# A change to a kernel

A Trainium2 kernel in Tile. Each change is traced through the code before it is run; then its result is given, and at the end why.

## The inputs

From the reference program:

~~~python
D_MODEL = 2048
BATCH = 1
SEQ = 256
DEPTH = 1
S5_WIDTH = D_MODEL // 2
S5_GROUP = 16
S5_GROUPS = S5_WIDTH // S5_GROUP
S5_STATE = 64
S5_DT_MIN = 0.001
S5_DT_MAX = 0.1
DN_HEADS = 8
DN_DK = 128
DN_DV = 128
DN_QK_WIDTH = DN_HEADS * DN_DK
DN_V_WIDTH = DN_HEADS * DN_DV
DN_CONV = 4
DN_CHUNK = 64
DN_DT_MIN = 0.001
DN_DT_MAX = 0.1
FFN_DIM = 5632
FFN_CONV = 3
NORM_EPS = 1e-6
OFF_U = S5_WIDTH
OFF_QKV = OFF_U + 2 * DN_QK_WIDTH + DN_V_WIDTH
OFF_Z = OFF_QKV + DN_V_WIDTH
OFF_BETA = OFF_Z + DN_HEADS
OFF_ALPHA = OFF_BETA + DN_HEADS
OFF_GS = OFF_ALPHA + D_MODEL
N_IN = OFF_GS + D_MODEL
SPLITS = [OFF_U, OFF_QKV, OFF_Z, OFF_BETA, OFF_ALPHA, OFF_GS]
kernel_name = "hybrid_s5_gdn_convffn"
~~~

The reference program's inputs, by name, type and shape:

~~~text
x: float32 [1, 256, 2048]
mix_norm_w: float32 [1, 2048]
w_in: float32 [1, 2048, 9232]
s5_log_dt: float32 [1, 64]
s5_a_re: float32 [1, 64, 64]
s5_a_im: float32 [1, 64, 64]
s5_b_re: float32 [1, 64, 64, 16]
s5_b_im: float32 [1, 64, 64, 16]
s5_c_re: float32 [1, 64, 16, 64]
s5_c_im: float32 [1, 64, 16, 64]
s5_d: float32 [1, 1024]
s5_glu_w: float32 [1, 1024, 4096]
dn_conv_w: float32 [1, 4, 3072]
dn_a_log: float32 [1, 8]
dn_dt_bias: float32 [1, 8]
dn_norm_w: float32 [1, 128]
dn_proj_w: float32 [1, 1024, 2048]
w_out: float32 [1, 2048, 2048]
ffn_norm_w: float32 [1, 2048]
ffn_up: float32 [1, 2048, 11264]
ffn_conv_w: float32 [1, 3, 11264]
ffn_down: float32 [1, 5632, 2048]
final_norm_w: float32 [2048]
~~~

## The kernel

This version passes the check below. Parts that the changes do not touch are left out, as marked.

~~~python
import math
from contextlib import ExitStack
import numpy as np
import concourse.bass as bass
import concourse.tile as tile
from concourse import mybir
from concourse._compat import with_exitstack
F32 = mybir.dt.float32
F32R = mybir.dt.float32r
AF = mybir.ActivationFunctionType
ALU = mybir.AluOpType
AX = mybir.AxisListType
PSUM = bass.MemoryType.PSUM
T = 256
D = 2048
KD = D // 128
S5W = 1024
NCT = S5W // 128
NQ = 32
M2 = T // 2
H = 8
DK = 128
FF = 5632
NFF = FF // 128
EPS = 1e-6
MAGIC = 1.5 * 2.0 ** 23
TWO_PI = 2.0 * math.pi
C1 = 6.28125
C2 = 1015.0 / 524288.0
C3 = float(np.float32(TWO_PI - C1 - C2))
PI_IN = 3.1415925
TURN = 6.2831850
RATES = (1.7, 0.8, 1.2, 2.0)
EVAC = 2500
WARM = 8
NORM = (2.3, 2.3)
STEPS = (2, 3, 4)
_C = {}
def _consts():
    cols = []
    off = 0
    def add(name, a):
        nonlocal off
        _C[name] = (off, off + a.shape[1])
        off += a.shape[1]
        cols.append(a.astype(np.float32))
    p = np.arange(128)
    r = p % 64
    par = p // 64
    c = np.arange(64)
    same = par[:, None] == par[None, :]
    add("ident", np.eye(128))
    add("e4", (p % 32 == 0)[:, None])
    add("sel", (p[:, None] % 16 == np.arange(16)[None, :]) & (p[:, None] < 32))
    first = off
    add("pw", np.stack([np.full(128, 0.5)] * 4 + [np.full(128, -0.5)] * 4, 1))
    add("i2", (r[:, None] == c[None, :]))
    add("neg", np.where(c[None, :] >= r[:, None], 0.0, -1e30))
    add("m1", ((r[:, None] % 2 == 0) & (c[None, :] == r[:, None] + 1)))
    for b in (2, 4, 8, 16, 32):
        rb, cb = r[:, None] // b, c[None, :] // b
        add(f"m{b}", (rb % 2 == 1) & (cb == rb - 1))
    second = off
    add("tri", (p[:, None] <= p[None, :]) & same)
    add("suf", (p[:, None] > p[None, :]) & same)
    add("par0", np.repeat((par == 0)[:, None], 128, 1))
    add("par1", np.repeat((par == 1)[:, None], 128, 1))
    add("same", same)
    return first, second, np.ascontiguousarray(np.concatenate(cols, 1))
NCONST_A, NCONST_B, _CONST = _consts()
_W = (128, 9, 264, 96)
COLS = [(sum(_W[:i]), sum(_W[:i + 1])) for i in range(4)]
NCOL_A, NCOL_B, NCOL = (COLS[i][1] for i in (1, 2, 3))
def f32(ap):
    return ap.bitcast(F32)
@with_exitstack
def hybrid_trunk(ctx: ExitStack, tc: tile.TileContext, x, x_t, cols, s5_bc, w_in, s5_glu_w, dn_a_log, dn_dt_bias,
                 dn_proj_w, w_out, ffn_up, ffn_down, final_norm_w, consts, out):
    nc = tc.nc
    V, A, G, PE, SP = nc.vector, nc.scalar, nc.gpsimd, nc.tensor, nc.sync
    x, out = x[0], out[0]
    w_in, glu_w, dn_proj_w, w_out = w_in[0], s5_glu_w[0], dn_proj_w[0], w_out[0]
    ffn_up, ffn_down = ffn_up[0], ffn_down[0]
    base = ctx.enter_context(tc.tile_pool(name="base", bufs=1))
    wp = ctx.enter_context(tc.tile_pool(name="wp", bufs=2))
    ev = ctx.enter_context(tc.tile_pool(name="ev", bufs=2))
    pmm = ctx.enter_context(tc.tile_pool(name="pmm", bufs=4, space=PSUM))
    paux = ctx.enter_context(tc.tile_pool(name="paux", bufs=4, space=PSUM))
    def aux():
        return paux.tile([128, 512], F32, tag="aux", name="aux")
# ... lines 91 to 94 left out
    def load(w, kc, kk, c0, ncol):
        wr = wp.tile([128, kk, ncol], F32, tag="wr", name="wr", bufs=3)
        with tc.high_priority(offset=3000):
            SP.dma_start(wr, w[kc * 128:(kc + kk) * 128, c0:c0 + ncol].rearrange("(k p) c -> p k c", p=128))
        return wr
    def load_split(w, kc, kk, c0, ncol):
        wr = ahead.pop(0) if ahead else load(w, kc, kk, c0, ncol)
        parts = []
        hk = kk // 2
        for i in range(2):
# ... lines 105 to 107 left out
            wh = pool.tile([128, hk, ncol], F32R, tag="wh", name="wh", bufs=nb)
            wl = pool.tile([128, hk, ncol], F32R, tag="wl", name="wl", bufs=nb)
# ... lines 110 to 114 left out
    def bank():
        return pmm.tile([128, 512], F32, tag="mm", name="mm")
    def stream(w, kt, c0, ncol, acts, on_tile, first_ct=None, halves=True, bank=bank):
        nt = ncol // 128
        ct0 = c0 // 128 if first_ct is None else first_ct
        kk = min(kt, 1024 // ncol)
        ps = [bank() for _ in range(nt)]
        for kc in range(0, kt, kk):
            for k, (wh, wl) in enumerate(load_split(w, kc, kk, c0, ncol)):
                kg = kc + k
                first, last = kg == 0, kg == kt - 1
                for j in range(nt):
                    cs = slice(j * 128, (j + 1) * 128)
                    if halves:
                        PE.matmul(ps[j], wh[:, cs], acts[:, kg, :], start=first, stop=False)
                    else:
                        PE.matmul(ps[j][:, :T], wh[:, cs], acts[:, kg, :T], start=first, stop=False)
                        PE.matmul(ps[j][:, :T], wh[:, cs], acts[:, kg, T:], start=False, stop=False)
                    PE.matmul(ps[j][:, :T], wl[:, cs], acts[:, kg, :T], start=False, stop=last)
            yield
        for j in range(nt):
            on_tile(ct0 + j, ps[j])
    def stream_tok(w, kt, c0, acts, on_block, col0=None, tail=0):
        ps = [bank() for _ in range(2)]
        def mms(kc, wt, h):
            for k, (wh, wl) in enumerate(wt):
                kg = kc + k
                hi = acts[:, kg, 128 * h:128 * (h + 1)]
                lo = acts[:, kg, T + 128 * h:T + 128 * (h + 1)]
                PE.matmul(ps[h], hi, wh, start=(kg == 0), stop=False)
                PE.matmul(ps[h], hi, wl, start=False, stop=False)
                PE.matmul(ps[h], lo, wh, start=False, stop=(kg == kt - 1))
# ... lines 147 to 160 left out
    def evac(ps, dst):
        tmp = ev.tile([128, T], F32, tag="evt", name="evt")
        A.copy(tmp, ps[:, T:])
        V.tensor_tensor(dst, ps[:, :T], tmp, op=ALU.add)
    def split(src, hi, lo):
        A.copy(hi, src)
        V.tensor_tensor(lo, src, f32(hi), op=ALU.subtract)
    def chain(*gens):
        for g in gens:
            yield from g
    def blocks(w, kt, c0, c1, acts, on_tile, first_ct=None, halves=True):
        for c in range(c0, c1, 256):
            yield from stream(w, kt, c, 256, acts, on_tile,
                              None if first_ct is None else first_ct + (c - c0) // 128, halves)
    def blocks_tok(w, kt, c0, c1, acts, on_block):
        for c in range(c0, c1, 512):
            yield from stream_tok(w, kt, c, acts, on_block, c - c0)
    later = []
    def defer(steps, f):
        later.append([steps, f])
    def drive(main, aux_gen=None, rate=1.0):
        acc = 0.0
        for _ in main:
            due = [e for e in later if e[0] <= 1]
            later[:] = [[n - 1, f] for n, f in later if n > 1]
            for _, f in due:
                f()
            if aux_gen is not None:
                acc += rate
                while acc >= 1.0:
                    acc -= 1.0
                    next(aux_gen, None)
    def drain(gen):
        for _ in gen:
            pass
    pcol = base.tile([128, NCOL_B], F32, name="pcol")
    cmix, cd, cff = (pcol[:, a:b] for a, b in COLS[:3])
    cff = cff.rearrange("p (k c) -> p k c", k=3)
    cst = base.tile([128, NCONST_A], F32, name="cst")
    half_pi = base.tile([128, 1], F32, name="half_pi")
    mh = base.tile([128, 2], F32, name="mh")
    rs = base.tile([128, 2], F32, name="rs")
    rb = base.tile([128, T], F32, name="rb")
    hbuf = base.tile([128, KD, 2 * T], F32R, tag="h", name="h1")
    p1stack = ExitStack()
    p1 = p1stack.enter_context(tc.tile_pool(name="p1", bufs=1))
    xt = p1.tile([128, KD, T], F32, tag="g16a", name="xt")
    xv = x_t.rearrange("(k p) t -> p k t", p=128)
    def C(name):
        a, b = _C[name]
        return cst[:, a:b]
    ident = C("ident")
    V.memset(half_pi, math.pi / 2)
    V.memset(mh, -0.5)
    p2stack = ExitStack()
    p2 = p2stack.enter_context(tc.tile_pool(name="p2", bufs=1))
    kq = p2.tile([128, 2, 4, 4, 2, 64], F32, name="kq")
    vv = p2.tile([128, 4, 4, 2, 64], F32, name="vv")
    zt = p2.tile([128, 4, 4, 2, 64], F32, name="zt")
    ustack = ExitStack()
    u = ustack.enter_context(tc.tile_pool(name="up", bufs=1)).tile([128, NCT, 2, M2], F32, name="u")
    s5stack = ExitStack()
    s5 = s5stack.enter_context(tc.tile_pool(name="s5", bufs=1))
    prm = s5.tile([128, NCOL - NCOL_B], F32, name="prm")
    lr, li, ldt = prm[:, :32], prm[:, 32:64], prm[:, 64:96]
    with tc.high_priority(offset=10000):
        last = None
        def then(dst, src):
            nonlocal last
            if last is None:
                last = SP.dma_start(dst, src)
            else:
                with tc.issue_after(last.ins):
                    last = SP.dma_start(dst, src)
        def then_w(k, n=2):
            nonlocal last
            if n == 2:
                ahead.append(wp.tile([128, 2, 512], F32, tag="wr", name="wr", bufs=3))
            then(ahead[-1][:, k % 2:k % 2 + n], w_in[k * 128:(k + n) * 128, :512].rearrange("(k p) c -> p k c", p=128))
        ahead.append(wp.tile([128, 2, 512], F32, tag="wr", name="wr", bufs=3))
        then_w(0, 1)
        then(xt[:, 0:2], xv[:, 0:2])
        then(pcol[:, :NCOL_A], cols[:, :NCOL_A])
        then_w(1, 1)
        then(prm, cols[:, NCOL_B:])
        then(xt[:, 2:4], xv[:, 2:4])
        then_w(2)
        then(xt[:, 4:6], xv[:, 4:6])
        then_w(4)
        then(xt[:, 6:8], xv[:, 6:8])
        then_w(6)
        then(xt[:, 8:12], xv[:, 8:12])
        then_w(8)
        then(cst, consts[:, :NCONST_A])
        then(xt[:, 12:16], xv[:, 12:16])
        then(pcol[:, NCOL_A:], cols[:, NCOL_A:NCOL_B])
    scr0 = s5.tile([128, 4096], F32, tag="scr", name="scr0")
    pos = [0]
    def sl(n, *dims):
        a = scr0[:, pos[0]:pos[0] + n]
        pos[0] += n
        return a
    eb, dt, lrdt, mag, th = (sl(32) for _ in range(5))
    ones = zt.rearrange("p n h g s -> p (n h g s)")[:, :128]
# ... lines 265 to 269 left out
    G.tensor_tensor(dt, eb, ldt, op=ALU.pow)
    def split_x(k):
        w = cmix[:, 96 + k:97 + k]
        A.activation(hbuf[:, k, :T], xt[:, k], AF.Copy, scale=w)
        V.scalar_tensor_tensor(hbuf[:, k, T:], xt[:, k], w, f32(hbuf[:, k, :T]), op0=ALU.mult, op1=ALU.subtract)
    def warm_up():
        ps = aux()
        for _ in range(WARM):
            PE.matmul(ps[:, :128], ones, ones, start=True, stop=True)
    warm_up()
    def norm_x():
        ps = aux()
        for k in range(KD):
            split_x(k)
            if k % 2:
                A.activation(sqx[:, T * (k - 1):T * (k + 1)], xt[:, k - 1:k + 1].rearrange("p k t -> p (k t)"), AF.Square)
            if k % 4 == 3:
                for j in range(4):
                    PE.matmul(ps[32 * j:32 * j + 32, :T], ones[:, :32], sqx[:, T * (k - 3 + j):T * (k - 2 + j)], start=(k == 3),
                              stop=(k == KD - 1), skip_group_check=True, tile_position=(0, 32 * j))
            if k == 5:
                V.tensor_tensor(lrdt, lr, dt, op=ALU.mult)
                V.tensor_tensor(th, li, dt, op=ALU.mult)
                recent["mag"] = G.tensor_tensor(mag, eb, lrdt, op=ALU.pow)
            yield
        with tc.high_priority(offset=1000):
            V.tensor_copy(tot, ps[:, :T])
        ps = aux()
        for h in range(2):
            PE.matmul(ps[:, h:h + 1], tot[:, 128 * h:128 * (h + 1)], C("e4"), start=True, stop=True)
        with tc.high_priority(offset=1000):
            V.tensor_scalar(rs, ps[:, :2], 1.0 / D, EPS, op0=ALU.mult, op1=ALU.add)
            recent["rs"] = G.tensor_tensor(rs, rs, mh, op=ALU.pow)
        yield
        with tc.high_priority(offset=1000):
            for h in range(2):
                A.activation(dg0[:, 128 * h:128 * (h + 1)], ident, AF.Copy, scale=rs[:, h:h + 1])
        ps = aux()
        PE.matmul(ps[:, :T], ones, dg0, start=True, stop=True)
        recent["rb"] = A.copy(rb, ps[:, :T])
        while not waiting:
            yield
        for ct, ps in waiting:
            on_u(ct, ps)
        yield
    bx = s5.tile([128, NCT, 2, 2, 128], F32, name="bx")
    ct_ = s5.tile([128, 4, NCT, 128], F32, name="ct")
    ht = s5.tile([128, NCT, 128], F32, name="ht")
    lo_t = s5.tile([128, NQ, 16], F32, name="lo_t")
    hi_t = s5.tile([128, NQ, 8], F32, name="hi_t")
    col = s5.tile([128, 5, NQ], F32, name="col")
    us = s5.tile([128, NCT, 2, M2], F32, name="us")
    def s5_prep():
        bn = s5.tile([128, 2, NQ, 16], F32, tag="X", name="bn")
        SP.dma_start(bn.rearrange("p i q h -> p i (q h)"), s5_bc[:, :2])
        n0, hl, ll = sl(32), sl(32), sl(32)
        V.tensor_scalar(n0, th, 1.0 / TWO_PI, MAGIC, op0=ALU.mult, op1=ALU.add)
        V.tensor_scalar(n0, n0, MAGIC, None, op0=ALU.subtract)
        V.scalar_tensor_tensor(hl, n0, -C1, th, op0=ALU.mult, op1=ALU.add)
        V.scalar_tensor_tensor(hl, n0, -C2, hl, op0=ALU.mult, op1=ALU.add)
# ... lines 330 to 337 left out
        V.tensor_scalar(nk, nk, MAGIC, None, op0=ALU.subtract)
# ... lines 339 to 342 left out
        V.tensor_tensor(ang, hk, lk, op=ALU.add)
# ... lines 344 to 349 left out
        A.activation(cs, ab, AF.Sin, bias=half_pi, scale=-1.0)
# ... lines 351 to 373 left out
        V.tensor_tensor(den, lr, lr, op=ALU.mult)
        V.tensor_tensor(t0, li, li, op=ALU.mult)
        V.tensor_tensor(den, den, t0, op=ALU.add)
        V.reciprocal(den, den)
        yield
        V.tensor_tensor(cr, nr, lr, op=ALU.mult)
        V.tensor_tensor(t0, ai, li, op=ALU.mult)
        V.tensor_tensor(cr, cr, t0, op=ALU.add)
        V.tensor_tensor(cr, cr, den, op=ALU.mult)
        V.tensor_tensor(ci, ai, lr, op=ALU.mult)
        V.tensor_tensor(t0, nr, li, op=ALU.mult)
        V.tensor_tensor(ci, ci, t0, op=ALU.subtract)
        V.tensor_tensor(ci, ci, den, op=ALU.mult)
        yield
        t1 = s5.tile([128, NQ, 16], F32, tag="tmp", name="t1", bufs=2)
        t2 = s5.tile([128, NQ, 16], F32, tag="tmp", name="t2", bufs=2)
        def cmul(o, i, f_re, f_im):
            fr = f_re[:, :, None].to_broadcast([128, NQ, 16])
            fi = f_im[:, :, None].to_broadcast([128, NQ, 16])
            V.tensor_tensor(t1, i[0], fr, op=ALU.mult)
            V.tensor_tensor(t2, i[1], fi, op=ALU.mult)
            V.tensor_tensor(o[0], t1, t2, op=ALU.subtract)
            yield
            V.tensor_tensor(t1, i[0], fi, op=ALU.mult)
            V.tensor_tensor(t2, i[1], fr, op=ALU.mult)
            V.tensor_tensor(o[1], t1, t2, op=ALU.add)
            yield
# ... lines 401 to 404 left out
        bm = p1.tile([128, 2, NQ, 2, 2, 16], F32, tag="g16a", name="bm")
# ... lines 406 to 411 left out
        for _ in range(STEPS[0]):
# ... lines 413 to 422 left out
        cn = s5.tile([128, 2, NQ, 16], F32, tag="tab", name="cn")
# ... lines 424 to 431 left out
        for q0 in range(0, NQ, 16):
            q = slice(q0, q0 + 16)
            t1 = s5.tile([128, 16, 32], F32, tag="tmp", name="t1", bufs=2)
            t2 = s5.tile([128, 16, 32], F32, tag="tmp", name="t2", bufs=2)
# ... lines 436 to 446 left out
        ps = aux()
# ... lines 448 to 458 left out
    def s5_tile(c):
        scr = s5.tile([128, 4, 1024], F32, tag="scr", name="scr")
        av, bv, zv, wv = (scr[:, i, :].rearrange("p (q i m) -> p q i m", q=4, i=2) for i in range(4))
        tab = s5.tile([128, 2, 4, M2], F32, tag="tab", name="tab")
        tn = s5.tile([128, 4, 8, 16], F32, tag="tmp", name="tn", bufs=2)
        rn = s5.tile([128, 4, 8, 16], F32, tag="tmp", name="rn", bufs=2)
# ... lines 465 to 467 left out
        V.tensor_scalar(rn, tn, MAGIC, None, op0=ALU.add)
        V.scalar_tensor_tensor(tn, rn, MAGIC, tn, op0=ALU.subtract, op1=ALU.subtract)
# ... lines 470 to 493 left out
        X = s5.tile([128, 2, 4, M2 + 1], F32, tag="X", name="X")
# ... lines 495 to 502 left out
        ps = aux()
# ... lines 504 to 515 left out
    def s5_all():
        yield from s5_prep()
        for c in range(NCT):
            yield from s5_tile(c)
    def on_u(ct, ps):
        with tc.high_priority(offset=EVAC):
            V.tensor_tensor(u[:, ct].rearrange("p e m -> p m e"), ps[:, :T].rearrange("p (m e) -> p m e", e=2),
                            rb.rearrange("p (m e) -> p m e", e=2), op=ALU.mult)
        if ct % 4 == 3:
            cs = slice(ct - 3, ct + 1)
            for s in range(2):
                for b in range(2):
                    for e in range(2):
                        pr = 2 * s + b
                        G.dma_start(us[64 * b + 32 * e:64 * b + 32 * e + 32, cs, s, :], u[32 * pr:32 * pr + 32, cs, e, :])
    waiting = []
    def on_u_late(ct, ps):
        waiting.append((ct, ps))
    def chunked(t, hd):
        return t[:, :, hd % 4, hd // 4, :]
    def by_chunk(ap):
        return ap.rearrange("p (n s) -> p n s", n=4)
    def on_qkv(ct, ps):
        c = ct - 8
        pad = ev.tile([128, 3 + T], F32, tag="pad", name="pad")
        G.memset(pad[:, :3], 0.0)
        with tc.high_priority(offset=EVAC):
            V.tensor_tensor(pad[:, 3:], ps[:, :T], rb, op=ALU.mult)
        acc = ev.tile([128, T], F32, tag="cacc", name="cacc")
        A.activation(acc, pad[:, 3:], AF.Copy, scale=cmix[:, 72 + c:73 + c])
        for k in (2, 1, 0):
            V.scalar_tensor_tensor(acc, pad[:, k:k + T], cmix[:, 24 * k + c:24 * k + c + 1], acc, op0=ALU.mult, op1=ALU.add)
        A.activation(chunked(kq[:, 1 - c // 8] if c < 16 else vv, c % 8), by_chunk(acc), AF.Silu)
    def on_z(ct, ps):
        tmp = ev.tile([128, T], F32, tag="evt", name="evt")
        with tc.high_priority(offset=EVAC):
            V.tensor_tensor(tmp, ps[:, :T], rb, op=ALU.mult)
        A.activation(chunked(zt, ct - 32), by_chunk(tmp), AF.Silu)
    nx = norm_x()
    for _ in range(4):
        next(nx)
    s5g = chain(nx, s5_all())
    drive(stream(w_in, KD, 0, 512, hbuf, on_u_late, halves=False), nx, NORM[0])
    drive(stream(w_in, KD, 512, 256, hbuf, on_u, halves=False, bank=aux), nx, NORM[1])
    drain(nx)
    drive(stream(w_in, KD, 768, 256, hbuf, on_u, halves=False), s5g, RATES[0])
    drive(blocks(w_in, KD, 1024, 4096, hbuf, on_qkv, halves=False), s5g, RATES[1])
    drive(blocks(w_in, KD, 4096, 5120, hbuf, on_z, halves=False), s5g, RATES[2])
    g1 = p1.tile([128, 2, D], F32, tag="g16a", name="g1")
    def gate(dst):
        def f(c0, h, ps):
            recent["sig"] = A.activation(dst[:, h, c0:c0 + 512], ps, AF.Sigmoid, scale=rs[:, h:h + 1])
        return f
    drive(blocks_tok(w_in, KD, 5136, 7184, hbuf, gate(g1)), s5g, RATES[2])
    drain(s5g)
    s5stack.close()
    rstack = ExitStack()
    rp_ = rstack.enter_context(tc.tile_pool(name="rp", bufs=1, side="right"))
    ys5 = rp_.tile([128, NCT, 2 * T], F32R, name="ys5")
    ydn = rp_.tile([128, H, 2 * T], F32R, name="ydn")
    g2 = rp_.tile([128, 2, D], F32, name="g2")
    with tc.issue_after(recent["sig"].ins):
        for c in range(NCT):
            y = ev.tile([128, T], F32, tag="cacc", name="yg")
# ... lines 580 to 582 left out
    dn = p2stack.enter_context(tc.tile_pool(name="dn", bufs=1))
    gt = dn.tile([128, 16], F32, name="gt")
    bt = dn.tile([128, 16], F32, name="bt")
    eg = dn.tile([128, 4, 16], F32, name="eg")
    neg_eg = dn.tile([128, 16], F32, name="neg_eg")
    dtab = dn.tile([128, 16, 64], F32, name="dtab")
    st = dn.tile([128, 2, 4, 128], F32, name="st")
    cst2 = dn.tile([128, NCONST_B - NCONST_A], F32, name="cst2")
    sums = dn.tile([128, 4, 128], F32, tag="vn", name="sums")
    same = dn.tile([128, 128], F32, tag="sq", name="same", bufs=2)
    vec = dn.tile([128, 2, H], F32, name="vec")
    SP.dma_start(cst2, consts[:, NCONST_A:NCONST_B])
    SP.dma_start(sums.rearrange("p i n -> p (i n)"), consts[:, NCONST_B:NCONST_B + 512])
    SP.dma_start(same, consts[:, NCONST_B + 512:])
    SP.dma_start(vec[:, 0], dn_a_log[0:1].to_broadcast([128, H]))
    SP.dma_start(vec[:, 1], dn_dt_bias[0:1].to_broadcast([128, H]))
    def K(name):
        a, b = _C[name]
        return cst2[:, a - NCONST_A:b - NCONST_A]
    def stream_ba():
        ps = bank()
        wr = wp.tile([128, KD, 16], F32, tag="wr", name="wr", bufs=3)
        SP.dma_start(wr, w_in[:, 5120:5136].rearrange("(k p) c -> p k c", p=128))
        for kc in range(0, KD, 4):
            wb = wp.tile([128, 4, 128], F32R, tag="wh", name="wb", bufs=4)
            G.memset(f32(wb[:, :, 32:]), 0.0)
            split(wr[:, kc:kc + 4], wb[:, :, :16], wb[:, :, 16:32])
            for k in range(4):
                PE.matmul(ps, wb[:, k, :], hbuf[:, kc + k, :], start=(kc + k == 0), stop=(kc + k == KD - 1))
            yield
        recent["ba"] = ps
    def decays(ps):
        bap = ev.tile([128, T], F32, tag="cacc", name="bap")
        A.copy(bap[:32], ps[:32, T:])
        V.tensor_tensor(bap[:32], ps[:32, :T], bap[:32], op=ALU.add)
        V.tensor_tensor(bap[:32], bap[:32], rb[:32], op=ALU.mult)
        for _ in range(STEPS[1]):
            yield
        na = dn.tile([128, 1, H], F32, name="na")
        A.activation(na[:, 0], vec[:, 0], AF.Exp)
        pt = aux()
        for n in range(4):
            for g in range(2):
                PE.matmul(pt[64 * g:64 * g + 64, 16 * n:16 * (n + 1)], bap[:32, 64 * n:64 * n + 64], C("sel")[:32], start=True, stop=True)
        pv = pt[:, :64].rearrange("p (n s e) -> p n s e", n=4, s=2)
        w = dn.tile([128, 16, 4, H], F32, tag="o", name="w", bufs=2)
        xa, m, ab, e, s, s2, p, t, b = (w[:, i] for i in range(9))
        A.activation(b, pv[:, :, 0, :], AF.Exp, scale=-1.0)
        V.tensor_scalar(b, b, 1.0, None, op0=ALU.add)
        V.tensor_tensor(xa, pv[:, :, 1, :], vec[:, 1:2].to_broadcast([128, 4, H]), op=ALU.add)
        V.tensor_scalar(m, xa, 0.0, None, op0=ALU.max)
        V.scalar_tensor_tensor(ab, xa, -1.0, xa, op0=ALU.mult, op1=ALU.max)
        A.activation(e, ab, AF.Exp, scale=-1.0)
        V.tensor_scalar(t, e, 2.0, None, op0=ALU.add)
        V.reciprocal(t, t)
        V.tensor_tensor(s, e, t, op=ALU.mult)
        V.tensor_tensor(s2, s, s, op=ALU.mult)
# ... lines 640 to 642 left out
        V.scalar_tensor_tensor(p, p, 1.0, s, op0=ALU.add, op1=ALU.mult)
        V.scalar_tensor_tensor(m, p, 2.0, m, op0=ALU.mult, op1=ALU.add)
        g4, b4 = (a.rearrange("p (n h) -> p n h", n=4) for a in (gt, bt))
        for g in range(2):
            r, hs = slice(64 * g, 64 * g + 64), slice(4 * g, 4 * g + 4)
            V.reciprocal(b4[r], b[r, :, hs])
            V.scalar_tensor_tensor(g4[r], m[r, :, hs], -1.0, na[r, :, hs].to_broadcast([64, 4, 4]), op0=ALU.mult, op1=ALU.mult)
        for _ in range(STEPS[2]):
            yield
        pc = aux()
        for i in range(4):
            PE.matmul(pc[:, 16 * i:16 * (i + 1)], sums[:, i, :], gt, start=True, stop=True)
        gc = dn.tile([128, 16], F32, name="gc")
        A.activation(eg.rearrange("p i n -> p (i n)"), pc[:, :64], AF.Exp)
        V.tensor_copy(gc, pc[:, :16])
        V.tensor_scalar(neg_eg, eg[:, 0], -1.0, None, op0=ALU.mult)
        for q in range(2):
            gb = gc[:, 8 * q:8 * q + 8, None].to_broadcast([128, 8, 64])
            dg = dn.tile([128, 8, 64], F32, tag="vs", name="dg", bufs=2)
            V.tensor_tensor(dg, K("i2")[:, None, :].to_broadcast([128, 8, 64]), gb, op=ALU.mult)
            yield
            pd = aux()
            PE.matmul(pd, same, dg.rearrange("p h c -> p (h c)"), start=True, stop=True)
            t = dn.tile([128, 8, 64], F32, tag="o", name="t", bufs=2)
            V.tensor_tensor(t, pd.rearrange("p (h c) -> p h c", h=8), gb, op=ALU.subtract)
            V.tensor_tensor(t, t, K("neg")[:, None, :].to_broadcast([128, 8, 64]), op=ALU.add)
            A.activation(dtab[:, 8 * q:8 * q + 8], t, AF.Exp)
    def h4(ap):
        return ap.rearrange("p (h c) -> p h c", h=4)
    def bc4(ap, n):
        return ap[:, :, None].to_broadcast([ap.shape[0], 4, n])
    def cat(ap):
        return ap.rearrange("p h c -> p (h c)")
    held = {}
    def dn_pre(n):
        i4 = slice(4 * n, 4 * n + 4)
        sm = dn.tile([128, 6, 8], F32, tag="sm", name="sm", bufs=4)
        ssq, rp, brk, f_ = (sm[:, i] for i in range(4))
        ke = dn.tile([128, 4, 128], F32, tag="ke", name="ke", bufs=3)
        for i in range(2):
            ps = aux()
            for h in range(4):
                PE.transpose(ps[:, 128 * h:128 * (h + 1)], kq[:, i, n, h].rearrange("p g s -> p (g s)"), ident)
            sq = dn.tile([128, 128], F32, tag="sq", name="sq", bufs=2)
            for h in range(4):
                A.activation(sq, ps[:, 128 * h:128 * (h + 1)], AF.Square, accum_out=ssq[:, 4 * i + h:4 * i + h + 1])
            if i == 0:
                V.tensor_tensor(ke, h4(ps), bc4(eg[:, 1, i4], 128), op=ALU.mult)
            yield
        V.tensor_scalar(ssq, ssq, EPS, None, op0=ALU.add)
# ... lines 693 to 695 left out
        yield
        ps = aux()
        for h in range(4):
            for g in range(2):
                PE.matmul(ps[64 * g:64 * g + 64, 128 * h:128 * (h + 1)], kq[:, 0, n, h, g], kq[:, :, n, h, g],
                          start=True, stop=True)
        par = n % 2
        tm = dn.tile([128, 4, 64], F32, tag=f"tm{par}", name="tm")
        at = dn.tile([128, 4, 64], F32, tag="at", name="at", bufs=3)
        xm = dn.tile([128, 4, 64], F32, tag="xm", name="xm", bufs=3)
        nm = dn.tile([128, 4, 64], F32, tag=f"nm{par}", name="nm")
        pm = dn.tile([128, 4, 64], F32, tag=f"pm{par}", name="pm")
        psv = ps.rearrange("p (h i s) -> p h i s", h=4, i=2)
        V.tensor_tensor(tm, dtab[:, i4], bc4(brk[:, :4], 64), op=ALU.mult)
        V.tensor_tensor(tm, psv[:, :, 0], tm, op=ALU.mult)
        V.tensor_tensor(at, psv[:, :, 1], dtab[:, i4], op=ALU.mult)
        yield
        def cb(name):
            return K(name)[:, None, :].to_broadcast([128, 4, 64])
        def mm(lhs, rhs):
            ps = aux()
            for h in range(4):
                for g in range(2):
                    r = slice(64 * g, 64 * g + 64)
                    PE.matmul(ps[r, 64 * h:64 * (h + 1)], lhs[r, h, :], rhs[r, h, :], start=True, stop=True)
            return h4(ps[:, :256])
        V.tensor_tensor(xm, tm, cb("m1"), op=ALU.mult)
        V.tensor_tensor(xm, cb("i2"), xm, op=ALU.subtract)
        V.transpose(cat(nm), cat(xm))
        yield
        for b in (2, 4, 8, 16, 32):
            V.tensor_tensor(pm, mm(tm, nm), cb(f"m{b}"), op=ALU.mult)
            yield
            if b < 32:
                V.tensor_tensor(nm, nm, mm(xm, pm), op=ALU.subtract)
                V.transpose(cat(xm), cat(nm))
            else:
                done = V.tensor_tensor(xm, xm, mm(pm, xm), op=ALU.subtract)
            yield
        with tc.issue_after(done.ins):
            V.tensor_scalar(f_[:, :4], rp[:, 4:], DK ** -0.5, None, op0=ALU.mult)
        vs = dn.tile([128, 4, 128], F32, tag="vs", name="vs", bufs=2)
        ps = aux()
        for h in range(4):
            PE.transpose(ps[:, 128 * h:128 * (h + 1)], vv[:, n, h].rearrange("p g s -> p (g s)"), ident)
        V.tensor_tensor(vs, h4(ps), bc4(rp[:, :4], 128), op=ALU.mult)
        held[n] = sm, ke, at, xm, vs
        yield
    rows = [slice(64 * g, 64 * g + 64) for g in range(2)]
    def dn_loop(n):
        sm, ke, at, xm, vs = held.pop(n)
        _, rp, brk, f_, so, tt = (sm[:, i] for i in range(6))
        o = dn.tile([128, 4, 128], F32, tag="o", name="o", bufs=2)
        vn = dn.tile([128, 4, 128], F32, tag="vn", name="vn")
        first = n == 0
        if not first:
            ps = aux()
            for h in range(4):
                for g in range(2):
                    PE.matmul(ps[rows[g], 128 * h:128 * (h + 1)], kq[:, 0, n, h, g], st[:, g, h], start=True, stop=True)
            for h in range(4):
                V.scalar_tensor_tensor(vs[:, h], ps[:, 128 * h:128 * (h + 1)], neg_eg[:, 4 * n + h:4 * n + h + 1],
                                       vs[:, h], op0=ALU.mult, op1=ALU.add)
            ps = aux()
            for h in range(4):
                for g in range(2):
                    PE.matmul(ps[rows[g], 128 * h:128 * (h + 1)], kq[:, 1, n, h, g], st[:, g, h], start=True, stop=True)
            for h in range(4):
                A.activation(o[:, h], ps[:, 128 * h:128 * (h + 1)], AF.Copy, scale=eg[:, 0, 4 * n + h:4 * n + h + 1])
            yield
        ps = aux()
        for h in range(4):
            for g in range(2):
                PE.matmul(ps[rows[g], 128 * h:128 * (h + 1)], xm[rows[g], h, :], vs[rows[g], h, :], start=True, stop=True)
        V.tensor_tensor(vn, h4(ps), bc4(brk[:, :4], 128), op=ALU.mult)
        yield
        if n < 3:
            pss = [aux() for _ in range(2)]
            for h in range(4):
                for g in range(2):
                    PE.matmul(pss[g][:, 128 * h:128 * (h + 1)], ke[rows[g], h, :], vn[rows[g], h, :], start=True, stop=True)
            for g in range(2):
                if first:
                    A.copy(st[:, g], h4(pss[g]))
                else:
                    for h in range(4):
                        V.scalar_tensor_tensor(st[:, g, h], st[:, g, h], eg[:, 2 + g, 4 * n + h:4 * n + h + 1],
                                               pss[g][:, 128 * h:128 * (h + 1)], op0=ALU.mult, op1=ALU.add)
            yield
        ps = aux()
        for h in range(4):
            for g in range(2):
                PE.matmul(ps[rows[g], 128 * h:128 * (h + 1)], at[rows[g], h, :], vn[rows[g], h, :], start=True, stop=True)
        if first:
            A.copy(o, h4(ps))
        else:
            V.tensor_tensor(o, h4(ps), o, op=ALU.add)
        yield
        sq = dn.tile([128, 128], F32, tag="sq", name="sq", bufs=2)
        for h in range(4):
            A.activation(sq, o[:, h], AF.Square, accum_out=so[:, h:h + 1])
        V.tensor_tensor(tt[:, :4], f_[:, :4], f_[:, :4], op=ALU.mult)
        V.scalar_tensor_tensor(so[:, :4], so[:, :4], 1.0 / DK, tt[:, :4], op0=ALU.mult, op1=ALU.mult)
        V.tensor_scalar(so[:, :4], so[:, :4], EPS, None, op0=ALU.add)
        G.tensor_tensor(tt[:, :4], so[:, :4], K("pw")[:, 4:], op=ALU.pow)
        yield
        yield
        with tc.issue_after(recent["split"].ins):
            V.tensor_tensor(tt[:, :4], tt[:, :4], f_[:, :4], op=ALU.mult)
        V.tensor_tensor(o, o, bc4(tt[:, :4], 128), op=ALU.mult)
        ps = aux()
        for h in range(4):
            PE.transpose(ps[:, 128 * h:128 * (h + 1)], o[:, h, :], ident)
        y = dn.tile([128, 4, 2, 64], F32, tag="vn", name="y")
        V.scalar_tensor_tensor(y, ps.rearrange("p (h g s) -> p h g s", h=4, g=2), cd[:, 8:9], zt[:, n], op0=ALU.mult, op1=ALU.mult)
        hi, lo = (ydn[:, :, t + 64 * n:t + 64 * n + 64].rearrange("p (g h) s -> p h g s", g=2) for t in (0, T))
        split(y, hi, lo)
        yield
    def together(*gens):
        gens = list(gens)
        while gens:
            for g in list(gens):
                if next(g, StopIteration) is StopIteration:
                    gens.remove(g)
                else:
                    yield
    def dn_loops():
        for n in range(4):
            while n not in held:
                yield
            yield from dn_loop(n)
    def dn_all():
        yield from together(chain(dn_pre(0), dn_pre(2)), chain(dn_pre(1), dn_pre(3)), dn_loops())
    def on_a(c0, h, ps):
        g = g1[:, h, c0:c0 + 512]
        V.tensor_tensor(g, g, ps, op=ALU.mult)
    def on_b(c0, h, ps):
        tmp = ev.tile([128, 512], F32, tag="wide", name="wide", bufs=1)
        A.activation(tmp, ps, AF.Sigmoid)
        g = g1[:, h, c0:c0 + 512]
        V.tensor_tensor(g, g, tmp, op=ALU.mult)
    drive(stream_ba())
    dng = chain(decays(recent["ba"]), dn_all())
    drive(chain(blocks_tok(w_in, KD, 7184, 9232, hbuf, gate(g2)), blocks_tok(glu_w, 8, 0, D, ys5, on_a),
                blocks_tok(glu_w, 8, D, 2 * D, ys5, on_b)), dng, RATES[3])
    drain(dng)
    p2stack.close()
    mg = p1stack.enter_context(tc.tile_pool(name="mgp", bufs=1)).tile([128, KD, 2 * T], F32R, name="mg")
    def on_dp(c0, h, ps):
        g, m = g2[:, h, c0:c0 + 512], g1[:, h, c0:c0 + 512]
        V.tensor_tensor(g, g, ps, op=ALU.mult)
        V.tensor_tensor(m, m, g, op=ALU.add)
        def turn_over():
            pt = aux()
            for j in range(4):
                PE.transpose(pt[:, 128 * j:128 * (j + 1)], g1[:, h, c0 + 128 * j:c0 + 128 * (j + 1)], ident)
            c = c0 // 128
            split(h4(pt), mg[:, c:c + 4, 128 * h:128 * (h + 1)], mg[:, c:c + 4, T + 128 * h:T + 128 * (h + 1)])
        defer(1 + h, turn_over)
    drive(blocks_tok(dn_proj_w, 8, 0, D, ydn, on_dp))
    rstack.close()
    fs = ctx.enter_context(tc.tile_pool(name="fs", bufs=1, side="right"))
    x1 = fs.tile([128, 2, D], F32, name="x1")
    h2 = base.tile([128, KD, 2 * T], F32R, tag="h", name="h2")
    ssx = fs.tile([128, 2, 4], F32, name="ssx")
    rr = fs.tile([128, 4], F32, name="rr")
    r2b = fs.tile([128, T], F32, name="r2b")
    ones = fs.tile([128, 128], F32, name="ones")
    fnw = fs.tile([128, D], F32, name="fnw")
    sqs = fs.tile([128, 512], F32, name="sqs")
    V.memset(ones, 1.0)
    for h in range(2):
        SP.dma_start(x1[:, h, :], x[h * 128:(h + 1) * 128, :])
    def residual(c0, h, ps):
        b = c0 // 512
        xs = x1[:, h, c0:c0 + 512]
        V.tensor_tensor(xs, ps, xs, op=ALU.add)
        A.activation(sqs, xs, AF.Square, accum_out=ssx[:, h, b:b + 1])
    def on_out(c0, h, ps):
        residual(c0, h, ps)
        def turn_over():
            pt = aux()
            for j in range(4):
                PE.transpose(pt[:, 128 * j:128 * (j + 1)], x1[:, h, c0 + 128 * j:c0 + 128 * (j + 1)], ident)
            for j in range(4):
                ct = c0 // 128 + j
                w = cmix[:, 112 + ct:113 + ct]
                hi = h2[:, ct, 128 * h:128 * (h + 1)]
                A.activation(hi, pt[:, 128 * j:128 * (j + 1)], AF.Copy, scale=w)
                V.scalar_tensor_tensor(h2[:, ct, T + 128 * h:T + 128 * (h + 1)], pt[:, 128 * j:128 * (j + 1)], w, f32(hi), op0=ALU.mult, op1=ALU.subtract)
        defer(1 + h if c0 < D - 512 else 1, turn_over)
    def token_scale(h):
        V.tensor_reduce(rr[:, h:h + 1], ssx[:, h, :], axis=AX.X, op=ALU.add)
        V.tensor_scalar(rr[:, h:h + 1], rr[:, h:h + 1], 1.0 / D, EPS, op0=ALU.mult, op1=ALU.add)
        G.tensor_tensor(rr[:, 2 + h:3 + h], rr[:, h:h + 1], mh[:, :1], op=ALU.pow)
    for c in range(0, D, 512):
        drive(stream_tok(w_out, KD, c, mg, on_out))
    dg = fs.tile([128, 2, 128], F32, name="dg")
    def scale_all():
        for h in range(2):
            token_scale(h)
        for h in range(2):
            V.tensor_scalar(dg[:, h, :], ident, rr[:, 2 + h:3 + h], None, op0=ALU.mult)
    def spread():
        pt = aux()
        PE.matmul(pt[:, :T], ones, dg.rearrange("p h c -> p (h c)"), start=True, stop=True)
        V.tensor_copy(r2b, pt[:, :T])
# ... lines 903 to 905 left out
    fl = ctx.enter_context(tc.tile_pool(name="fl", bufs=1))
    ac = fl.tile([128, NFF, 2 * T], F32R, name="ac")
    def conv3(ct, ps, dst):
        pad = ev.tile([128, 3 + T], F32, tag="pad", name="pad")
        G.memset(pad[:, :2], 0.0)
        tmp = ev.tile([128, T], F32, tag="evt", name="evt")
        evac(ps, tmp)
        V.tensor_tensor(pad[:, 2:2 + T], tmp, r2b, op=ALU.mult)
        A.activation(dst, pad[:, 2:2 + T], AF.Copy, scale=cff[:, 2, ct:ct + 1])
        for k in (1, 0):
            V.scalar_tensor_tensor(dst, pad[:, k:k + T], cff[:, k, ct:ct + 1], dst, op0=ALU.mult, op1=ALU.add)
    sil = {}
    def on_up(ct, ps):
        if ct < NFF:
            a = fl.tile([128, T], F32, tag="upa", name="upa", bufs=4)
            conv3(ct, ps, a)
            A.activation(a, a, AF.Silu)
            sil[ct] = a
        else:
            v = ev.tile([128, T], F32, tag="cacc", name="upv")
            conv3(ct, ps, v)
            V.tensor_tensor(v, sil.pop(ct - NFF), v, op=ALU.mult)
            split(v, ac[:, ct - NFF, :T], ac[:, ct - NFF, T:])
# ... lines 929 to 949 left out
        drive(stream_tok(ffn_down, NFF, c, ac, on_down, tail=3 if c == D - 512 else 0))
_INS = ["x", "x_t", "cols", "s5_bc", "w_in", "s5_glu_w", "dn_a_log", "dn_dt_bias", "dn_proj_w", "w_out", "ffn_up",
# ... lines 952 to 954 left out
    def by_row(v):
        return v.reshape(-1, 128).T
    def by_pair(v):
        return v.reshape(NQ, 128).T
    def by_state(v):
        return v.reshape(NQ, 2, 64, 16).transpose(1, 2, 0, 3).reshape(128, 1, NQ * 16)
# ... lines 961 to 971 left out
def kernel(**inputs):
# ... lines 973 to 978 left out
    for name, a in lay_out(inputs).items():
        arrays[f"in_{name}_dram"] = a
        args.append(nc.dram_tensor(f"in_{name}_dram", a.shape, _mybir.dt.from_np(a.dtype), kind="ExternalInput").ap())
    args.append(nc.dram_tensor("out_0_dram", (1, T, D), F32, kind="ExternalOutput").ap())
# ... lines 983 to 987 left out
~~~

## The check

Each version is built for the chip and then run in the instruction-level simulator with its race detector on. The run must end, and the outputs must be finite and agree with the reference within bounds. A version can fail by a data race, a semaphore race, a deadlock, NaN or inf, wrong values, a read of memory that it has not written, or a refusal by the build. The simulator fills memory that was never written with NaN and refuses most reads of bytes that still belong to an earlier tile. Tile gives a tile its slot at its first write; tiles of one tag take their slots in the order in which the code first writes them, while other ready work may be reordered; a deadlock over slots is found when the kernel is built. The race detector takes semaphore waits and drains, with what follows from them, as order. Queue order serves between TensorE's matmuls and transposes, except in the row-tile case below; on another engine it does not order a compute instruction's write after an earlier compute instruction's read, whatever the distance. It also counts as data races, when nothing orders them, two engines on one PSUM bank and 32-partition quadrant, reads included; two matmuls from different row tiles of one tiling mode into one bank and quadrant; and two Pool instructions in which different Q7 cores both read or both write the same 16 partitions, the cores being counted from each operand's start partition. A wait on an engine's compute instruction covers its earlier compute instructions. Most reads of SBUF or PSUM bytes last written under another tensor's name are refused, padding included.

## Change 1, to the kernel above

~~~diff
--- before.py
+++ after.py
@@ -33,8 +33,8 @@
 RATES = (1.7, 0.8, 1.2, 2.0)
 EVAC = 2500
 WARM = 8
-NORM = (2.3, 2.3)
-STEPS = (2, 3, 4)
+NORM = (2.3, 2.0)
+STEPS = (2, 3, 4, 2)
 _C = {}
 def _consts():
     cols = []
@@ -58,8 +58,8 @@
     add("neg", np.where(c[None, :] >= r[:, None], 0.0, -1e30))
     add("m1", ((r[:, None] % 2 == 0) & (c[None, :] == r[:, None] + 1)))
     for b in (2, 4, 8, 16, 32):
-        rb, cb = r[:, None] // b, c[None, :] // b
-        add(f"m{b}", (rb % 2 == 1) & (cb == rb - 1))
+        e = p % 32 // b * 2
+        add(f"m{b}", c[None, :] // b == e[:, None] + 1)
     second = off
     add("tri", (p[:, None] <= p[None, :]) & same)
     add("suf", (p[:, None] > p[None, :]) & same)
@@ -193,9 +193,8 @@
     def drain(gen):
         for _ in gen:
             pass
-    pcol = base.tile([128, NCOL_B], F32, name="pcol")
-    cmix, cd, cff = (pcol[:, a:b] for a, b in COLS[:3])
-    cff = cff.rearrange("p (k c) -> p k c", k=3)
+    pcol = base.tile([128, NCOL_A], F32, name="pcol")
+    cmix, cd = (pcol[:, a:b] for a, b in COLS[:2])
     cst = base.tile([128, NCONST_A], F32, name="cst")
     half_pi = base.tile([128, 1], F32, name="half_pi")
     mh = base.tile([128, 2], F32, name="mh")
@@ -240,7 +239,7 @@
         ahead.append(wp.tile([128, 2, 512], F32, tag="wr", name="wr", bufs=3))
         then_w(0, 1)
         then(xt[:, 0:2], xv[:, 0:2])
-        then(pcol[:, :NCOL_A], cols[:, :NCOL_A])
+        then(pcol, cols[:, :NCOL_A])
         then_w(1, 1)
         then(prm, cols[:, NCOL_B:])
         then(xt[:, 2:4], xv[:, 2:4])
@@ -253,7 +252,6 @@
         then_w(8)
         then(cst, consts[:, :NCONST_A])
         then(xt[:, 12:16], xv[:, 12:16])
-        then(pcol[:, NCOL_A:], cols[:, NCOL_A:NCOL_B])
     scr0 = s5.tile([128, 4096], F32, tag="scr", name="scr0")
     pos = [0]
     def sl(n, *dims):
@@ -294,13 +292,16 @@
             yield
         with tc.high_priority(offset=1000):
             V.tensor_copy(tot, ps[:, :T])
+        for _ in range(2):
+            yield
         ps = aux()
         for h in range(2):
             PE.matmul(ps[:, h:h + 1], tot[:, 128 * h:128 * (h + 1)], C("e4"), start=True, stop=True)
         with tc.high_priority(offset=1000):
             V.tensor_scalar(rs, ps[:, :2], 1.0 / D, EPS, op0=ALU.mult, op1=ALU.add)
             recent["rs"] = G.tensor_tensor(rs, rs, mh, op=ALU.pow)
-        yield
+        for _ in range(3):
+            yield
         with tc.high_priority(offset=1000):
             for h in range(2):
                 A.activation(dg0[:, 128 * h:128 * (h + 1)], ident, AF.Copy, scale=rs[:, h:h + 1])
@@ -556,8 +557,7 @@
         next(nx)
     s5g = chain(nx, s5_all())
     drive(stream(w_in, KD, 0, 512, hbuf, on_u_late, halves=False), nx, NORM[0])
-    drive(stream(w_in, KD, 512, 256, hbuf, on_u, halves=False, bank=aux), nx, NORM[1])
-    drain(nx)
+    drive(stream(w_in, KD, 512, 256, hbuf, on_u, halves=False, bank=aux), s5g, NORM[1])
     drive(stream(w_in, KD, 768, 256, hbuf, on_u, halves=False), s5g, RATES[0])
     drive(blocks(w_in, KD, 1024, 4096, hbuf, on_qkv, halves=False), s5g, RATES[1])
     drive(blocks(w_in, KD, 4096, 5120, hbuf, on_z, halves=False), s5g, RATES[2])
@@ -589,7 +589,7 @@
     st = dn.tile([128, 2, 4, 128], F32, name="st")
     cst2 = dn.tile([128, NCONST_B - NCONST_A], F32, name="cst2")
     sums = dn.tile([128, 4, 128], F32, tag="vn", name="sums")
-    same = dn.tile([128, 128], F32, tag="sq", name="same", bufs=2)
+    same = ev.tile([128, 128], F32, tag="pad", name="same")
     vec = dn.tile([128, 2, H], F32, name="vec")
     SP.dma_start(cst2, consts[:, NCONST_A:NCONST_B])
     SP.dma_start(sums.rearrange("p i n -> p (i n)"), consts[:, NCONST_B:NCONST_B + 512])
@@ -625,7 +625,7 @@
             for g in range(2):
                 PE.matmul(pt[64 * g:64 * g + 64, 16 * n:16 * (n + 1)], bap[:32, 64 * n:64 * n + 64], C("sel")[:32], start=True, stop=True)
         pv = pt[:, :64].rearrange("p (n s e) -> p n s e", n=4, s=2)
-        w = dn.tile([128, 16, 4, H], F32, tag="o", name="w", bufs=2)
+        w = dn.tile([128, 16, 4, H], F32, tag="o", name="w")
         xa, m, ab, e, s, s2, p, t, b = (w[:, i] for i in range(9))
         A.activation(b, pv[:, :, 0, :], AF.Exp, scale=-1.0)
         V.tensor_scalar(b, b, 1.0, None, op0=ALU.add)
@@ -663,7 +663,7 @@
             yield
             pd = aux()
             PE.matmul(pd, same, dg.rearrange("p h c -> p (h c)"), start=True, stop=True)
-            t = dn.tile([128, 8, 64], F32, tag="o", name="t", bufs=2)
+            t = dn.tile([128, 8, 64], F32, tag="o", name="t")
             V.tensor_tensor(t, pd.rearrange("p (h c) -> p h c", h=8), gb, op=ALU.subtract)
             V.tensor_tensor(t, t, K("neg")[:, None, :].to_broadcast([128, 8, 64]), op=ALU.add)
             A.activation(dtab[:, 8 * q:8 * q + 8], t, AF.Exp)
@@ -674,6 +674,11 @@
     def cat(ap):
         return ap.rearrange("p h c -> p (h c)")
     held = {}
+    rows = [slice(64 * g, 64 * g + 64) for g in range(2)]
+    tbs = [dn.tile([128, 4, 128], F32, name=f"tb{i}") for i in range(2)]
+    xbs = [dn.tile([128, 4, 128], F32, name=f"xb{i}") for i in range(3)]
+    for t in tbs + xbs:
+        G.memset(t, 0.0)
     def dn_pre(n):
         i4 = slice(4 * n, 4 * n + 4)
         sm = dn.tile([128, 6, 8], F32, tag="sm", name="sm", bufs=4)
@@ -683,7 +688,7 @@
             ps = aux()
             for h in range(4):
                 PE.transpose(ps[:, 128 * h:128 * (h + 1)], kq[:, i, n, h].rearrange("p g s -> p (g s)"), ident)
-            sq = dn.tile([128, 128], F32, tag="sq", name="sq", bufs=2)
+            sq = ev.tile([128, 128], F32, tag="pad", name="sq")
             for h in range(4):
                 A.activation(sq, ps[:, 128 * h:128 * (h + 1)], AF.Square, accum_out=ssq[:, 4 * i + h:4 * i + h + 1])
             if i == 0:
@@ -700,37 +705,67 @@
                 PE.matmul(ps[64 * g:64 * g + 64, 128 * h:128 * (h + 1)], kq[:, 0, n, h, g], kq[:, :, n, h, g],
                           start=True, stop=True)
         par = n % 2
-        tm = dn.tile([128, 4, 64], F32, tag=f"tm{par}", name="tm")
+        tb, xb = tbs[par], xbs[n % 3]
         at = dn.tile([128, 4, 64], F32, tag="at", name="at", bufs=3)
-        xm = dn.tile([128, 4, 64], F32, tag="xm", name="xm", bufs=3)
         nm = dn.tile([128, 4, 64], F32, tag=f"nm{par}", name="nm")
-        pm = dn.tile([128, 4, 64], F32, tag=f"pm{par}", name="pm")
+        tm = ev.tile([128, 4, 64], F32, tag="cacc", name="tm")
         psv = ps.rearrange("p (h i s) -> p h i s", h=4, i=2)
         V.tensor_tensor(tm, dtab[:, i4], bc4(brk[:, :4], 64), op=ALU.mult)
         V.tensor_tensor(tm, psv[:, :, 0], tm, op=ALU.mult)
+        for g in range(2):
+            A.copy(tb[rows[g], :, 64 * g:64 * g + 64], tm[rows[g]])
         V.tensor_tensor(at, psv[:, :, 1], dtab[:, i4], op=ALU.mult)
         yield
         def cb(name):
             return K(name)[:, None, :].to_broadcast([128, 4, 64])
+        def transpose_nm():
+            xm = ev.tile([128, 4, 64], F32, tag="cacc", name="xm")
+            V.transpose(cat(xm), cat(nm))
+            for g in range(2):
+                A.copy(xb[rows[g], :, 64 * g:64 * g + 64], xm[rows[g]])
+        def even(t, b):
+            return t.rearrange("p h (j t b) -> p h j t b", t=2, b=b)[:, :, :, 0]
         def mm(lhs, rhs):
             ps = aux()
             for h in range(4):
-                for g in range(2):
-                    r = slice(64 * g, 64 * g + 64)
-                    PE.matmul(ps[r, 64 * h:64 * (h + 1)], lhs[r, h, :], rhs[r, h, :], start=True, stop=True)
-            return h4(ps[:, :256])
+                PE.matmul(ps[32 * h:32 * h + 32, :128], lhs[:, h], rhs[:, h], start=True, stop=True, tile_position=(0, 32 * h))
+            return ps[:, :128]
+        def turned(t):
+            ps = aux()
+            PE.transpose(ps[:, :128], t, ident)
+            return ps[:, :128]
+        xm = ev.tile([128, 4, 64], F32, tag="cacc", name="xm")
         V.tensor_tensor(xm, tm, cb("m1"), op=ALU.mult)
         V.tensor_tensor(xm, cb("i2"), xm, op=ALU.subtract)
         V.transpose(cat(nm), cat(xm))
+        for g in range(2):
+            A.copy(xb[rows[g], :, 64 * g:64 * g + 64], xm[rows[g]])
         yield
         for b in (2, 4, 8, 16, 32):
-            V.tensor_tensor(pm, mm(tm, nm), cb(f"m{b}"), op=ALU.mult)
+            ne = dn.tile([128, 4, 32], F32, tag=f"pm{par}", name="ne")
+            A.copy(ne.rearrange("p h (j b) -> p h j b", b=b), even(nm, b))
+            pt = ev.tile([128, 128], F32, tag="evt", name="pt")
+            V.tensor_tensor(pt.rearrange("p (g i) -> p g i", g=2), mm(ne, tb).rearrange("p (g i) -> p g i", g=2),
+                            K(f"m{b}")[:, None, :].to_broadcast([128, 2, 64]), op=ALU.mult)
+            yield
+            pm = dn.tile([128, 4, 32], F32, tag=f"pm{par}", name="pm")
+            A.copy(cat(pm), turned(pt))
             yield
             if b < 32:
-                V.tensor_tensor(nm, nm, mm(xm, pm), op=ALU.subtract)
-                V.transpose(cat(xm), cat(nm))
+                qt = ev.tile([128, 128], F32, tag="evt", name="qt")
+                A.copy(qt, mm(pm, xb))
+                yield
+                V.tensor_tensor(even(nm, b), even(nm, b), turned(qt).rearrange("p (h j b) -> p h j b", h=4, b=b), op=ALU.subtract)
+                transpose_nm()
             else:
-                done = V.tensor_tensor(xm, xm, mm(pm, xm), op=ALU.subtract)
+                ps = aux()
+                for h in range(4):
+                    for g in range(2):
+                        PE.matmul(ps[64 * g:64 * g + 32, 32 * h:32 * h + 32], pm[rows[g], h], xb[rows[g], h, 64 * g + 32:64 * g + 64],
+                                  start=True, stop=True)
+                for g in range(2):
+                    done = V.tensor_scalar(xb[64 * g:64 * g + 32, :, 64 * g + 32:64 * g + 64],
+                                           ps[64 * g:64 * g + 32, :128].rearrange("p (h c) -> p h c", h=4), -1.0, None, op0=ALU.mult)
             yield
         with tc.issue_after(done.ins):
             V.tensor_scalar(f_[:, :4], rp[:, 4:], DK ** -0.5, None, op0=ALU.mult)
@@ -739,13 +774,12 @@
         for h in range(4):
             PE.transpose(ps[:, 128 * h:128 * (h + 1)], vv[:, n, h].rearrange("p g s -> p (g s)"), ident)
         V.tensor_tensor(vs, h4(ps), bc4(rp[:, :4], 128), op=ALU.mult)
-        held[n] = sm, ke, at, xm, vs
-        yield
-    rows = [slice(64 * g, 64 * g + 64) for g in range(2)]
+        held[n] = sm, ke, at, xb, vs
+        yield
     def dn_loop(n):
-        sm, ke, at, xm, vs = held.pop(n)
+        sm, ke, at, xb, vs = held.pop(n)
         _, rp, brk, f_, so, tt = (sm[:, i] for i in range(6))
-        o = dn.tile([128, 4, 128], F32, tag="o", name="o", bufs=2)
+        o = dn.tile([128, 4, 128], F32, tag="o", name="o")
         vn = dn.tile([128, 4, 128], F32, tag="vn", name="vn")
         first = n == 0
         if not first:
@@ -765,8 +799,7 @@
             yield
         ps = aux()
         for h in range(4):
-            for g in range(2):
-                PE.matmul(ps[rows[g], 128 * h:128 * (h + 1)], xm[rows[g], h, :], vs[rows[g], h, :], start=True, stop=True)
+            PE.matmul(ps[:, 128 * h:128 * (h + 1)], xb[:, h], vs[:, h], start=True, stop=True)
         V.tensor_tensor(vn, h4(ps), bc4(brk[:, :4], 128), op=ALU.mult)
         yield
         if n < 3:
@@ -791,15 +824,15 @@
         else:
             V.tensor_tensor(o, h4(ps), o, op=ALU.add)
         yield
-        sq = dn.tile([128, 128], F32, tag="sq", name="sq", bufs=2)
+        sq = ev.tile([128, 128], F32, tag="pad", name="sq")
         for h in range(4):
             A.activation(sq, o[:, h], AF.Square, accum_out=so[:, h:h + 1])
         V.tensor_tensor(tt[:, :4], f_[:, :4], f_[:, :4], op=ALU.mult)
         V.scalar_tensor_tensor(so[:, :4], so[:, :4], 1.0 / DK, tt[:, :4], op0=ALU.mult, op1=ALU.mult)
         V.tensor_scalar(so[:, :4], so[:, :4], EPS, None, op0=ALU.add)
         G.tensor_tensor(tt[:, :4], so[:, :4], K("pw")[:, 4:], op=ALU.pow)
-        yield
-        yield
+        for _ in range(STEPS[3]):
+            yield
         with tc.issue_after(recent["split"].ins):
             V.tensor_tensor(tt[:, :4], tt[:, :4], f_[:, :4], op=ALU.mult)
         V.tensor_tensor(o, o, bc4(tt[:, :4], 128), op=ALU.mult)
@@ -862,8 +895,10 @@
     r2b = fs.tile([128, T], F32, name="r2b")
     ones = fs.tile([128, 128], F32, name="ones")
     fnw = fs.tile([128, D], F32, name="fnw")
+    cff = fs.tile([128, 3, 88], F32, name="cff")
     sqs = fs.tile([128, 512], F32, name="sqs")
     V.memset(ones, 1.0)
+    SP.dma_start(cff.rearrange("p k c -> p (k c)"), cols[:, NCOL_A:NCOL_B])
     for h in range(2):
         SP.dma_start(x1[:, h, :], x[h * 128:(h + 1) * 128, :])
     def residual(c0, h, ps):
~~~

### Trace

1. Hunks in diff order.
 - `NORM` second rate 2.0; `STEPS` gains a fourth entry, 2.
 - Masks `m2`..`m32` redefined by `e = p % 32 // b * 2`; still 64 columns wide.
 - `pcol` shrinks to `NCOL_A`; its trailing DMA goes; `cff` becomes an `fs` tile loaded by SP.
 - `norm_x` gets two extra yields after `tot`, and three in place of one after `rs`.
 - The 512-column stream now drives `s5g`; `drain(nx)` is removed.
 - `same` and both `sq` tiles move to `ev` tag `pad`; tag `o` drops to one buffer.
 - `tbs`, `xbs` are new persistent zeroed tiles. In `dn_pre`, `tm` and `xm` move to `ev` tag `cacc`; `pt`, `qt` use tag `evt`; `ne`, `pm` share `pm{par}`.
 - `dn_loop` multiplies by the block-diagonal `xb`. The two yields become `range(STEPS[3])`, the same count.

2. `NORM`: is `rb` written in program order before any `on_u` reads it? The first stream has kt = 16, kk = min(16, 1024//512) = 2, so 8 yields at 2.3 give 18 calls. With the four earlier calls, `nx` is at 22. The new `norm_x` yields 16 times for k, 2 after `tot`, 3 after `rs`: 21. Call 22 therefore emits `dg0`, the broadcast matmul and `A.copy(rb, ps[:, :T])`, then stops at `while not waiting`. After that, `on_u_late` fills `waiting`. In the second stream kk = 4, giving 4 yields × 2.0 = 8 calls; the first of them runs `on_u` for ct 0..3, the second ends `nx`, and the rest enter `s5_prep`. So `on_u(4)` and `on_u(5)` come after the write of `rb`. Two `aux` banks are held by that stream and two stay free; the printed `aux()` of `s5_prep` lies beyond its cmul steps. Closed as far as printed lines show.

3. `cff`: who writes it before `conv3`? `SP.dma_start(cff.rearrange(...), cols[:, NCOL_A:NCOL_B])` covers 264 = 3·88 columns under that name. The slice `cff[:, 2, ct:ct + 1]` is the old layout. `COLS[:2]` reach NCOL_A = 137, the new width of `pcol`. Sound.

4. Masks and algebra. Old P = tmᵀ·nm, kept where the row block is odd and the column block is one less. New `mm(ne, tb)` puts on partition 32h+j, column 64g+i, the sum over k of ne[(g,k),h,j]·tm[(g,k),h,i] = P[i, even column j]. For b = 2, j = 3: e = 3//2·2 = 2, and columns with c//2 = 3 are kept, as before. `turned(pt)` gives `pm` on (g,i), (h,j). `mm(pm, xb)` turned back gives xmᵀP at the even columns, subtracted from `even(nm, b)`. For b = 32 the product lands on rows 64g..64g+31, columns 64g+32..64g+63, where `xb` was zero, so writing minus the product equals the old subtraction. The values agree.

5. PSUM and row tiles. `mm` has K = 128 and writes quadrant h, with `tile_position=(0, 32 * h)` as in `norm_x`: one row tile. At b = 32, g = 0 uses rows 0..63 into quadrant 0 and g = 1 uses rows 64..127 into quadrant 2. The Trainium skill's PSUM page makes the conflict one of bank × quadrant, and these differ. No accumulation spans matmuls, so `start=True` clearing bits does no harm.

6. Reuse of `xbs[n % 3]`: does `dn_pre(3)` write `xbs[0]` before `dn_loop(0)` is traced reading it? `held[0]` and `held[1]` are set in the same round of `together`; in that round `dn_loops` steps into `dn_loop(0)`, whose first step (n = 0) emits the four `xb[:, h]` matmuls. `dn_pre(3)` starts only in the next round. The full 64×64 diagonal copies also overwrite the stale off-diagonal 32-block. In order.

7. Tag `o` with one buffer: `w`, `t`, `t`, then each `o`. The reads of `w` (b4 and g4) precede the first `t`; the `Exp` into `dtab` reads `t` before the next. Nothing there needs two at once. `ne`/`pm`: `ne` is last read by `mm(ne, tb)`, on which `pt`, and hence the write of `pm`, depends. Also consistent.

8. Tag `pad`: `same` is read by two `pd` matmuls inside `decays`, all before the `sq` tiles; each `sq` is only a throwaway output. Tag `evt`: `pt0`, `pt1` fill both slots; each is freed by its own PE transpose into PSUM, which writes no `evt` tile. `qt` then gets a slot. Clear.

9. Tag `cacc`: `ev` has `bufs=2` and these calls give no other count, so there are two slots. In one step of `dn_pre`, `V.tensor_tensor(tm, dtab[:, i4], ...)` first writes `tm`, then comes a `yield`. In the next step `xm = ev.tile(..., tag="cacc", name="xm")` is first written by `V.tensor_tensor(xm, tm, cb("m1"), op=ALU.mult)`, which reads `tm`. How many are live? `dn_all` runs `chain(dn_pre(0), dn_pre(2))` and `chain(dn_pre(1), dn_pre(3))` through `together`, one step each in turn; both bodies have the same yields, whatever 693-695 compute, so they stay in lockstep.
 - Round r, first generator: tm0 takes slot A.
 - Round r, second generator: tm1 takes slot B.
 - Round r, `dn_loops`: only yields, since `held` is empty.
 - Round r+1, first generator: xm0 needs a slot.

10. Can either slot be free for xm0? Slot A is released after tm0's last accessor, which is the very instruction that first writes xm0. Slot B is released after tm1's last accessor, `V.tensor_tensor(xm, tm, cb("m1"))` of n = 1, which first writes xm1; tiles of one tag are first written in code order, so xm1 comes after xm0. Could reordering put xm0 ahead of tm1? The same rule on first writes forbids it: the order is tm0, tm1, xm0, xm1. Earlier `cacc` users (`bap`, `yg`, the `on_qkv` accumulators) are finished, and freeing them yields only these two slots. The main work driven alongside (`gate`, `on_a`, `on_b`) uses no `cacc`. Before the change, `tm{par}` and `xm` had tags of their own, so this cycle did not exist.

11. Weighing: the arithmetic, masks, banks, `xb` reuse and `rb` order hold in the printed lines. The one fault is the cycle in tag `cacc`: xm0 waits for a slot that only xm0's own write, or the later xm1's, can release. It does not depend on timing and would be met at scheduling, before any simulation. The forecast is a deadlock over slots found at the build.

Verdict before the run: it deadlocks (chance of passing: 5 in 100).

### Result

The version deadlocked.

~~~text
DeadlockException: Deadlock detected!
Tile xm_5200 (needed by I-5201, InstTensorTensor from kernel.py::738) is waiting for a slot of tag 'cacc' of pool 'ev' (bufs=2); all of that tag's slots are held by tm_5155, tm_5172.
Tile wh_7428 (needed by I-7430, InstTensorCopy from kernel.py::111) is waiting for a slot of tag 'wh' (without tag= or offset=, a tile's tag is its name) of pool 'wp' (bufs=4); all of that tag's slots are held by wh_7384, wh_7388, wh_7406, wh_7410.
Tile wr_7505 (needed by I-7506, InstDMACopy from kernel.py::98) is waiting for a slot of tag 'wr' (without tag= or offset=, a tile's tag is its name) of pool 'wp' (bufs=3); all of that tag's slots are held by wr_7426, wr_7448, wr_7476.
If the tiles on a line above must be live at the same time, raise bufs= for their tag or give some of them another tag.
  line 1018, in kernel: with _tile.TileContext(nc) as tc:
~~~

## Trying a fix

Steps 9 and 10 found this fault. The message matches them: xm_5200, first written at kernel.py::738, waits on tag cacc of ev (bufs=2), whose slots tm_5155 and tm_5172 hold. A repair must end tm's life within its own step; moving the yield does so without taking SBUF.

~~~diff
--- before.py
+++ after.py
@@ -716,5 +716,4 @@
             A.copy(tb[rows[g], :, 64 * g:64 * g + 64], tm[rows[g]])
         V.tensor_tensor(at, psv[:, :, 1], dtab[:, i4], op=ALU.mult)
-        yield
         def cb(name):
             return K(name)[:, None, :].to_broadcast([128, 4, 64])
@@ -741,4 +740,5 @@
         for g in range(2):
             A.copy(xb[rows[g], :, 64 * g:64 * g + 64], xm[rows[g]])
+        yield
         yield
         for b in (2, 4, 8, 16, 32):
~~~

The first writes now run tm0, xm0, tm1, xm1. Two slots suffice, since tm1 needs only the slot that xm0's write and the copies into tb release. The yield count and the SBUF total stay the same, and no PSUM bank is held across a step. The lines for wh and wr likely follow from the same block. The risk is a fault that the build never reached, such as a race at the b = 32 matmuls or wrong values in the new solve. Chance of passing: 80 in 100.

The patched version passed the check.

The pass confirms that two `cacc` slots suffice once `tm` is read for the last time in the step that writes it, and that nothing hidden behind the stall fails the check. The patched version was not run on a chip. The patch cures the fault for the check and keeps the whole change. It gives up one interleaving point before `xm` and leaves an empty step after it. The try's "A repair must end tm's life within its own step" is too strict: a third buffer for `cacc`, or another tag for `tm`, as the message proposes, would also break the cycle, the third buffer at a cost in SBUF. No other printed place needs the mend.

## Why change 1 failed

The rule that decides the case comes from the check's text and the message: a tile takes its slot at its first write and keeps it until its last accessor, and tiles of one tag are first written in code order. In the original passing kernel `tm{par}` and `xm` (`bufs=3`) had tags of their own in `dn`, so neither could wait for the other's slot.

On a chip. The build stops while the instructions are being ordered, so no program exists and nothing reaches a chip.

The trace in hindsight. The forecast was right, and for the real cause; steps 9 and 10 decided it.

Step 1, "The 512-column stream now drives `s5g`", is false: that stream starts at column 512 and is 256 wide; the 512-wide one still drives `nx`. Step 2, "the second ends `nx`, and the rest enter `s5_prep`", is false by one: `chain` passes on within the second call, so calls 2 to 8, seven of them, run `s5_prep`. Neither touches the finding.

Step 2 rested partly on left-out lines of `s5_prep`, as it said. Step 9 leaned on the unseen 693-695, but both generators share that code. The patched version leaves the lines behind steps 3 to 8 as they were, apart from the place of one `yield`, and its pass settles for the check the doubts closed there. No second fault showed.

To carry over. When a change moves tiles of interleaved generators into one shared tag, list the first writes in code order across the generators. If a tile's first write also reads an earlier tile of that tag, the generator that writes it needs two slots at that point; if a `yield` stands between the two writes, the other generator can take the second slot.
